# A change to a kernel

A Trainium2 kernel in Tile. Each change is traced through the code before it is run; then its result is given, and at the end why.

## The inputs

From the reference program:

~~~python
D_MODEL = 1024
BATCH = 1
SEQ = 256
DEPTH = 1
MEM_LEN = 256
HEAD_DIM = 128
ATTN_HEADS = 6
ATTN_KV_HEADS = 2
ATTN_GROUP = ATTN_HEADS // ATTN_KV_HEADS
WINDOW = 128
BLOCK = 128
ROPE_DIM = HEAD_DIM // 4
ROPE_THETA = 500000.0
LRU_WIDTH = 768
LRU_BLOCKS = 6
LRU_BLOCK_W = LRU_WIDTH // LRU_BLOCKS
CONV_WIDTH = 4
CONV_LEFT = CONV_WIDTH // 2
LRU_C = 8.0
MEM_HEADS = 4
N_BRANCH = 3
PEER_HEADS = 8
PEER_KEYS = 128
PEER_EXPERTS = PEER_KEYS * PEER_KEYS
PEER_QDIM = 256
PEER_HALF = PEER_QDIM // 2
PEER_TOPK = 16
PEER_CHUNK = 128
EPS = 1e-6
NEG_INF = -1e30
ATTN_Q_W = ATTN_HEADS * HEAD_DIM
ATTN_KV_W = ATTN_KV_HEADS * HEAD_DIM
MEM_Q_W = MEM_HEADS * HEAD_DIM
GATE_W = N_BRANCH * D_MODEL
IN_W = ATTN_Q_W + 2 * ATTN_KV_W + 2 * LRU_WIDTH + MEM_Q_W + GATE_W
DEPTH_2 = 2
CHUNK = 64
HEAD_DIM_2 = 64
N_MIX_HEADS = D_MODEL // HEAD_DIM_2
SELF_HEADS = N_MIX_HEADS - MEM_HEADS
SWA_KV_HEADS = 3
SWA_GROUP = SELF_HEADS // SWA_KV_HEADS
WINDOW_CHUNKS = WINDOW // CHUNK
def setup_inputs(seed=0):
    out = dict(first_inputs(seed))
    for name, value in second_inputs(seed + 1).items():
        if name != "x":
            out[name + "_2"] = value
    return out
def setup_inputs(seed=0):
    import zlib
    import numpy as np
    out = dict(_drawn_inputs(seed))
    spreads = {}
    factors = {'g_mix': 2.704,
     'g_mem': 7.698,
     'gate_b': 7.988,
     'attn_sink': 64.0,
     'lru_br': 22.965,
     'lru_bi': 16.587,
     'attn_sinks_2': 8.0,
     'b_router_2': 6.066,
     'g_ffn': 8.0}
    for name, (base, spread) in spreads.items():
        noise = np.random.default_rng([zlib.crc32(name.encode()), seed]).standard_normal(out[name].shape)
        drawn = base * np.exp(spread * noise) if base else spread * noise
        out[name] = __import__('jax').numpy.asarray(drawn.astype(out[name].dtype))
    for name, factor in factors.items():
        out[name] = (out[name] * factor).astype(out[name].dtype)
    return out
~~~

## The kernel

This version passes the check below. Parts that the changes do not touch are left out, as marked.

~~~python
from contextlib import ExitStack
import numpy as np
import concourse.bass as bass
import concourse.tile as tile
from concourse import mybir
F32 = mybir.dt.float32
FR = mybir.dt.float32r
BF = mybir.dt.bfloat16
HF = mybir.dt.float16
I32 = mybir.dt.int32
U32 = mybir.dt.uint32
AF = mybir.ActivationFunctionType
OP = mybir.AluOpType
# ... lines 14 to 16 left out
D = 1024
# ... lines 18 to 36 left out
def constants():
    i = np.arange(128)
    blocks = [np.eye(128), np.broadcast_to(i[None, :], (128, 128))]
    pa = np.zeros((128, 128))
    pb = np.zeros((128, 128))
# ... lines 42 to 57 left out
    tri = (i[:, None] < i[None, :]).astype(np.float64)
# ... lines 59 to 121 left out
class Stream:
    def __init__(self, nc, pool, nraw, nhl):
        self.nc = nc
        self.items, self.pos, self.nl, self.ns = [], 0, 0, 0
        self.raws, self.split, self.held = {}, {}, None
        self.clock = 0
        self.still, self.late = False, []
        self.free = {"raw": [], "hl": []}
        self.extend(pool, nraw, nhl, None, "b")
    def extend(self, pool, nraw, nhl, limit, tag):
        for i in range(nraw):
            self.free["raw"].append((-1, limit, pool, f"raw{tag}{i}"))
        for i in range(nhl):
            self.free["hl"].append((-1, limit, pool, f"w{tag}{i}"))
    def add(self, key, ap, lo=0, hi=None):
        for i in range(lo, ap.shape[0] if hi is None else hi):
            self.items.append((key, ap[i], ap.shape[2]))
    def end(self, key):
        return max(i for i, t in enumerate(self.items) if t[0] == key) + 1
# ... lines 141 to 177 left out
    def lows(self, most=99):
        for h, l, r, n, rf in self.late[:most]:
            self.nc.vector.tensor_sub(l[:, :n], r[:, :n], h[:, :n].bitcast(F32))
            self._give("raw", rf)
        self.late = self.late[most:]
    def load(self):
        did = False
        while self.nl < len(self.items) and self._load():
            did = True
        return did
    def ahead(self):
        while True:
            did = self.load()
            if self.ns < self.nl and self._split():
                did = True
            if not did:
                return
# ... lines 195 to 217 left out
    for n, _ in enumerate(main):
# ... lines 219 to 228 left out
    for _ in main:
# ... lines 230 to 237 left out
def run(g):
    for _ in g:
        pass
class Stop(Exception):
    pass
class Pools(ExitStack):
    def __exit__(self, *e):
        super().__exit__(None, None, None)
        return False
def program(ctx, tc, A, out, dbg=None, stop=None, force=False):
    nc = tc.nc
    V, T, G, E = nc.vector, nc.scalar, nc.gpsimd, nc.tensor
    def dump(name, ap):
        if dbg is not None and name in dbg:
            nc.gpsimd.dma_start(dbg[name], ap)
# ... lines 253 to 255 left out
    def pool(stack, name, bufs=1, side=None):
        kw = {} if side is None else {"side": side}
        return stack.enter_context(tc.tile_pool(name=name, bufs=bufs, reuse_waits="tile", **kw))
# ... lines 259 to 265 left out
    st = Stream(nc, strm, 5, 3)
    def pa():
        return psum.tile([128, 512], F32, name="pa")
    def pb():
        return psum.tile([128, 512], F32, name="pb")
# ... lines 271 to 276 left out
    def mm(p, a, b, s, e):
        E.matmul(p, a, b, start=s, stop=e)
# ... lines 279 to 286 left out
    def split_to(h, l, src):
        T.activation(h, src, AF.Copy)
        V.tensor_sub(l, src, h.bitcast(F32))
# ... lines 290 to 335 left out
    def tail_tm(key, nk, R, xh, xl, acc, after, first=True):
        def one(t, k, h, l):
            ts = slice(t * 128, t * 128 + 128)
            for n in range(2):
                s = slice(n * 512, n * 512 + 512)
                mm_tm(acc[t][n], h[:, s], l[:, s], xh(k)[:, ts], xl(k)[:, ts], first and k == 0, k == nk - 1)
        for k in range(nk - R):
            h, l = st.take(key)
            for t in range(2):
                one(t, k, h, l)
            yield
        held = [st.keep(key) for _ in range(R)]
        for t in range(2):
            for i, (h, l, f) in enumerate(held):
                one(t, nk - R + i, h, l)
                if t:
                    st.free_hl(f)
                if i < R - 1:
                    yield
            after(t)
            yield
    xt = resid.tile([128, 2, D], F32, name="xt")
    XH = resid.tile([128, 8, 256], FR, name="XH")
    XL = resid.tile([128, 8, 256], FR, name="XL")
# ... lines 360 to 376 left out
        for _ in range(3):
# ... lines 378 to 382 left out
    def rms_a(src, junk, acc=None):
# ... lines 384 to 396 left out
    def ln_a(x, acc):
        b = small.tile([128, 2, 6], F32, name="bn")
        for n, s in enumerate(HS):
            if acc is not None:
                V.scalar_tensor_tensor(x[:, s], x[:, s], ALPHA, acc[n], op0=OP.mult, op1=OP.add)
            V.bn_stats(b[:, n], x[:, s])
        return b
    def ln_b(x, b, gB, bB, done=None):
        mv = small.tile([128, 2], F32, name="mv")
        V.bn_aggr(mv, b)
        V.tensor_scalar(mv[:, 1:2], mv[:, 1:2], 1e-5, None, op0=OP.add)
        r = rsqrt(mv[:, 1:2], 1)
        for n, s in enumerate(HS):
            V.scalar_tensor_tensor(x[:, s], x[:, s], mv[:, 0:1], gB[:, s], op0=OP.subtract, op1=OP.mult)
            V.scalar_tensor_tensor(x[:, s], x[:, s], r[:, :1], bB[:, s], op0=OP.mult, op1=OP.add)
            if done is not None:
                done(n)
    def boundary(a, b, fm, fill=()):
        hold = {}
        def after(t):
            hold[t] = a(t)
            if t == 0:
                b(0, hold[0])
            else:
                st.still = True
                fm(0)
                b(1, hold[1])
                for g in fill:
                    run(g())
                st.ahead()
                fm(1)
                st.still = False
                st.lows()
        return after
    def log1p(e, s, q, p):
        V.tensor_scalar(q, e, 2.0, None, op0=OP.add)
# ... lines 433 to 438 left out
        V.scalar_tensor_tensor(p, p, 1.0, s, op0=OP.add, op1=OP.mult)
        V.tensor_scalar(p, p, 2.0, None, op0=OP.mult)
# ... lines 441 to 476 left out
    def attention(tp, heads, mode, scale, finish, tri=False, mask=None, sinkb=None, cumq=None, ncum=None, lag=2):
# ... lines 478 to 491 left out
        def s2(h):
# ... lines 493 to 504 left out
            if mode == "win":
# ... lines 506 to 508 left out
                V.tensor_copy(s3_[:, :, 256:257], sinkb[:, None, h:h + 1].to_broadcast([128, 2, 1]))
# ... lines 510 to 512 left out
            elif mode == "swa":
                V.scalar_tensor_tensor(sc[:, :128], p[:, :128], scale, mask[:, :128], op0=OP.mult, op1=OP.add)
                V.scalar_tensor_tensor(sc[:, 129:385], p[:, 128:384], scale, mask[:, 128:384], op0=OP.mult, op1=OP.add)
                V.tensor_copy(sc[:, 128:386:257], sinkb[:, h:h + 1].to_broadcast([128, 2]))
# ... lines 517 to 530 left out
            for i in range(2):
                T.activation(es[i], src[i], AF.Exp, bias=mx[:, i:i + 1], scale=esc, accum_out=den[:, i:i + 1])
            P[h] = es, den
        def s3(h):
            es, den = P[h]
            V.reciprocal(den, den)
# ... lines 537 to 539 left out
        def s4(h):
            es = P.pop(h)[0]
            p = pa()
            blocks = [(0, 0), (1, 0)] + ([] if tri else [(0, 1)]) + [(1, 1)]
            for n_, (qt, kt) in enumerate(blocks):
                E.transpose(p[:, n_ * 128:n_ * 128 + 128], es[qt][:, kt * 128:kt * 128 + 128], ident)
            t = tp.tile([128, 512], F32, name="pt", bufs=2)
            if h % 2:
                T.activation(t[:, :W], p[:, :W], AF.Copy)
# ... lines 549 to 551 left out
        def s5(h):
            t = PT.pop(h)
            hd = heads[h]
            if hd["first"]:
                po[0] = pa()
            p = po[0][hd["base"]:hd["base"] + hd["d"], :256]
            mm(p, hd["v"](0), t[:, :256], True, False)
            if tri:
                mm(p[:, 128:], hd["v"](1), t[:, 256:384], False, True)
            else:
                mm(p, hd["v"](1), t[:, 256:], False, True)
# ... lines 563 to 605 left out
    st.add("kv1v", A["w_kv2v1"])
# ... lines 607 to 610 left out
    st.add("wo21", A["w_o21"])
# ... lines 612 to 616 left out
    def kvm_k(l, mh, ml):
        dst = misc[:, l * 1024:l * 1024 + 512]
        yield from lin_fm(f"kv{l}k", (0,), mh, ml, lambda m, p: T.activation(dst, p, AF.Copy))
    def kvm_v(l, mh, ml):
        def ev(accs):
            for t in range(2):
                T.activation(misc[:, l * 1024 + 512 + t * 256:l * 1024 + 768 + t * 256], accs[t][0][0], AF.Copy)
        yield from lin_tm(f"kv{l}v", 8, 4, 256, mh, ml, lambda: [[(pa()[:, :256], 0, 256)] for t in range(2)], ev)
    km2 = [misc[:, l * 1024:l * 1024 + 512].rearrange("p (m t) -> p m t", m=2) for l in range(2)]
    vm2 = [misc[:, l * 1024 + 512:l * 1024 + 1024].rearrange("p (a b) -> p a b", a=2) for l in range(2)]
    with Pools() as pha:
# ... lines 628 to 635 left out
        catH = pA.tile([128, 16, 256], FR, name="catH")
        catL = pA.tile([128, 16, 256], FR, name="catL")
# ... lines 638 to 642 left out
        phl = Pools()
        pha.push(lambda *e: phl.close())
        pl = pool(phl, "pl")
        xpad = pl.tile([128, 6, 260], F32, name="xpad")
        xc = pl.tile([128, 6, 256], F32, name="xc")
        rg = pl.tile([128, 2, 6, 256], F32, name="rg")
        ig = pl.tile([128, 2, 6, 256], F32, name="ig")
        gl = pl.tile([128, 6, 256], F32, name="gl")
        tz = [flat(xpad)[:, :1536].rearrange("p (a b) -> p a b", a=6), pl.tile([128, 6, 256], F32, name="tz")]
# ... lines 652 to 655 left out
        nc.sync.dma_start(xt[:, 0], A["x"][:, 0])
        nc.scalar.dma_start(xt[:, 1], A["x"][:, 1])
        nc.scalar.dma_start(gB[0], rows(A["gmix"], D))
        ident = load_const(const, "ident", nc.scalar)
        st.load()
# ... lines 661 to 663 left out
        C, Sn, rope_work = rope_tables(pA, A["pos"], 0, flat(gl), "ra")
        perm = load_const(pA, "perma")
        iota = load_const(const, "iota")
        G.memset(xpad[:, :, 0:2], 0.0)
        G.memset(xpad[:, :, 258:260], 0.0)
        ss = small.tile([128, 2, 2], F32, name="ss2")
        for t in range(2):
            for n, s in enumerate(HS):
                T.activation(hn[t][:, s], xt[:, t, s], AF.Square, accum_out=ss[:, t, n:n + 1])
        for i in range(2):
            nc.scalar.dma_start(mt[:, i], A["mem"][:, i])
        nc.scalar.dma_start(gB[1], rows(A["gmem"], D))
        v2 = small.tile([128, 2], F32, name="rv2")
        V.tensor_add(v2, ss[:, :, 0], ss[:, :, 1])
        V.tensor_scalar(v2, v2, 1.0 / D, 1e-6, op0=OP.mult, op1=OP.add)
        r = rsqrt(v2, 2)
        for t in range(2):
            for s in HS:
                V.scalar_tensor_tensor(hn[t][:, s], xt[:, t, s], r[:, t:t + 1], gB[0][:, s], op0=OP.mult, op1=OP.mult)
            to_fm(hn[t], t, XH, XL)
# ... lines 684 to 688 left out
        def ev_xl(m, p):
            T.activation(xpad[:, m:m + 2, 2:258], p.rearrange("p (m t) -> p m t", m=2), AF.Copy)
        def conv(m):
            for i in (m, m + 1):
                T.activation(xc[:, i], xpad[:, i, 0:256], AF.Identity, scale=cw[:, i:i + 1], bias=cb[:, i:i + 1])
# ... lines 694 to 704 left out
        weave(lin_fm("xl", range(0, 6, 2), XH, XL, ev_xl), (mem_in(), 1.0, 0))
        for t in range(2):
            to_fm(hn[2 + t], t, mh, ml)
        def lru():
            c8 = pl.tile([128, 12], F32, name="c8")
            n8 = pl.tile([128, 12], F32, name="n8")
            ab = pl.tile([128, 12], F32, name="ab")
            lg = [pl.tile([128, 12], F32, name=f"lg{i}") for i in range(3)]
            V.scalar_tensor_tensor(ab, lam, -1.0, lam, op0=OP.mult, op1=OP.max)
            T.activation(ab, ab, AF.Exp, scale=-1.0)
# ... lines 715 to 718 left out
            for d in range(2):
                for kind, dst, b in ((0, rg, br), (1, ig, bi)):
                    for h in range(0, 6, 2):
                        p = pa()
                        for i in range(2):
                            mm(p[:, i * 256:i * 256 + 256], lw[:, (d * 2 + kind) * 6 + h + i], xc[:, h + i], True, True)
                        for i in range(2):
                            c = d * 6 + h + i
                            T.activation(dst[:, d, h + i], p[:, i * 256:i * 256 + 256], AF.Sigmoid, bias=b[:, c:c + 1])
                        yield
                if d == 0:
                    log1p(ab, *lg)
                    V.tensor_scalar(n8, lam, -1.0, 0.0, op0=OP.mult, op1=OP.max)
                    V.tensor_add(n8, n8, lg[2])
                    V.tensor_scalar(c8, n8, -8.0, None, op0=OP.mult)
                    V.tensor_scalar(n8, n8, 8.0, None, op0=OP.mult)
                G.tensor_mul(ig[:, d], ig[:, d], xc)
            for d in range(2):
                for h in range(6):
                    c = d * 6 + h
                    T.activation(tz[d][:, h], rg[:, d, h], AF.Tanh, scale=n8[:, c:c + 1])
                    T.activation(rg[:, d, h], rg[:, d, h], AF.Exp, scale=c8[:, c:c + 1])
                    if h % 2:
                        yield
                for h in range(0, 6, 2):
                    p = pa()
# ... lines 745 to 750 left out
            for d in range(2):
                for q in (slice(0, 3), slice(3, 6)):
# ... lines 753 to 763 left out
            for q in (slice(0, 3), slice(3, 6)):
# ... lines 765 to 768 left out
                split_to(catH[:, 6:12][:, q], catL[:, 6:12][:, q], ig[:, 0, q])
                yield
        def copy_to(dst):
            return lambda m, p: T.activation(flat(dst[:, m:m + 2]), p, AF.Copy)
        later = []
        def ev_qk(m, p):
            T.activation(flat(qk[:, m:m + 2]), p, AF.Copy)
            later.append(lambda: rope(qk, m, 2, perm, C, Sn, tmpA))
        def ev_kvv(accs):
            for t in range(2):
                T.activation(vm[:, t], accs[t][0][0], AF.Copy)
        def ev_v(accs):
            for t in range(2):
                T.activation(va[:, t], accs[t][0][0], AF.Copy)
        def acc1(n):
            return lambda: [[(pb()[:, :n], 0, n)] for t in range(2)]
        blk_m = Blocks("mrg")
        def gates(mp):
            gt = gts[mp % 2]
            for b in range(3):
                p = pa()
                for i in range(2):
                    fm_tile(p[:, i * 256:i * 256 + 256], blk_m, 8, XH, XL)
                    if i == 0:
                        yield
                for i in range(2):
                    c = b * 8 + mp * 2 + i
                    T.activation(gt[:, b, i], p[:, i * 256:i * 256 + 256], AF.Identity, bias=vec[:, c:c + 1])
                yield
        def fin(o):
            return lambda h, p: split_to(catH[:, o + h], catL[:, o + h], p)
# ... lines 800 to 807 left out
        main = chain(lin_fm("kvk", (0, 2), mh, ml, copy_to(km)),
                     lin_tm("kvv", 8, 2, 512, mh, ml, acc1(512), ev_kvv),
                     lin_fm("qk", (6,), XH, XL, ev_qk),
                     lin_tm("v", 8, 4, 256, XH, XL, acc1(256), ev_v),
                     lin_fm("qk", (0, 2, 4), XH, XL, ev_qk),
                     lin_fm("qm", (0, 2), XH, XL, copy_to(qm)),
                     lin_fm("gl", (0, 2, 4), XH, XL, copy_to(gl)),
# ... lines 815 to 817 left out
        run(lru_)
        run(att_)
        dump("qk", qk)
        dump("lru", ig[:, 0])
        phl.close()
        dump("cat", catH.bitcast(F32))
        phase_end("mix")
        p1 = pool(pha, "p1m")
        mgH = p1.tile([128, 8, 256], FR, name="mgH")
        mgL = p1.tile([128, 8, 256], FR, name="mgL")
        st.extend(p1, 1, 2, st.end("wo"), "m")
        def proj(mp):
            gf = gts[mp % 2].rearrange("p b m t -> p b (m t)")
            T.activation(flat(gf), flat(gf), AF.Sigmoid)
            pp = [pb(), pb(), pb()]
# ... lines 833 to 839 left out
            G.tensor_add(gf[:, 0], gf[:, 0], gf[:, 1])
            V.tensor_add(gf[:, 0], gf[:, 0], gf[:, 2])
            split_to(flat(mgH[:, mp * 2:mp * 2 + 2]), flat(mgL[:, mp * 2:mp * 2 + 2]), gf[:, 0])
        for mp in range(4):
            proj(mp)
            if mp + 2 < 4:
                run(gates(mp + 2))
        acc = [[pb(), pb()] for _ in range(2)]
        hn = [flat(qk[:, i * 4:i * 4 + 4]) for i in range(2)]
        gB = flat(qm)
        nc.gpsimd.dma_start(gB, rows(A["gffn"], D))
        run(tail_tm("wo", 8, 4, lambda k: mgH[:, k], lambda k: mgL[:, k], acc,
                    boundary(lambda t: rms_a(xt[:, t], hn[t], acc[t]),
                             lambda t, ss: rms_b(xt[:, t], ss, gB, hn[t]),
                             lambda t: to_fm(hn[t], t, XH, XL))))
        dump("x1", xt)
        phase_end("x1")
    ph1, ph0 = Pools(), Pools()
    ctx.push(lambda *e: ph1.close())
    ctx.push(lambda *e: ph0.close())
    act = [None, pool(ph1, "pR", side="right").tile([128, 64, 256], F32, name="act1")]
# ... lines 861 to 866 left out
    nc.gpsimd.dma_start(x1d, xt)
    taken = {}
    def scratch(name, n, dt=F32, bufs=1):
        if name not in taken:
            o = sum(v[1] * v[2] for v in taken.values())
            taken[name] = [o, n, bufs, 0]
            assert o + n * bufs <= 40 * 256
        t = taken[name]
        o = t[0] + (t[3] % bufs) * n
# ... lines 876 to 880 left out
    def top16(src, val, idx):
        rest = [scratch("mrep", 256, bufs=4)[:, :a.shape[1]] for a in src]
# ... lines 883 to 889 left out
        for a, v, i, r in z:
            V.max_index(i[:, :8], v[:, :8], a)
# ... lines 892 to 895 left out
        for a, v, i, r in z:
            V.max_index(i[:, 8:], v[:, 8:], r)
        yield
    io16 = scratch("io16", 128, BF).rearrange("p (a b) -> p a b", b=16)
    def routing():
        V.tensor_copy(io16, iota[:, :16, None].to_broadcast([128, 16, 16]))
        for tt in range(2):
            t = slice(tt * 128, tt * 128 + 128)
            tv = c3(scratch("tv", 256))
            tu = c3(scratch("tu", 256, U32))
            ti = c3(scratch("ti", 128, BF))
            for c in range(4):
                p = pa()
                for i in range(4):
                    hp = c * 4 + i
                    mm(p[:, i * 128:i * 128 + 128], qf[:, hp, t], keys[:, hp], True, True)
# ... lines 912 to 917 left out
            bu = c3(scratch("bu", 128, U32))
            for h in range(0, 8, 2):
                cand = [c3(scratch("cand", 256, bufs=4)) for _ in range(2)]
                for i in range(2):
                    V.tensor_tensor(cand[i], tv[:, 2 * (h + i), :, None].to_broadcast([128, 16, 16]),
                                    tv[:, 2 * (h + i) + 1, None, :].to_broadcast([128, 16, 16]), op=OP.add)
# ... lines 924 to 927 left out
            V.tensor_tensor(gs, bv, bv[:, :, 0:1].to_broadcast([128, 8, 16]), op=OP.subtract)
            T.activation(gs, gs, AF.Exp)
            sel = [c3(scratch(f"sel{i}", 128)) for i in range(2)]
            jb = [c3(scratch(f"jb{i}", 64, BF)) for i in range(2)]
            iu = [c3(scratch(f"iu{i}", 128, U32)) for i in range(2)]
# ... lines 933 to 938 left out
            V.reciprocal(sm, sm)
            V.tensor_tensor(gs, gs, sm[:, :, None].to_broadcast([128, 8, 16]), op=OP.mult)
            yield
            for w in range(2):
                for h in (0, 4):
                    eq = scratch("eq", 512, BF, bufs=2).rearrange("p (h j k) -> p h j k", h=4, j=16)
                    V.tensor_tensor(eq, io16[:, None].to_broadcast([128, 4, 16, 16]),
                                    jb[w][:, h:h + 4, None, :].to_broadcast([128, 4, 16, 16]), op=OP.is_equal)
                    yield
                    yield
                    V.tensor_tensor(eq, eq, ti[:, 2 * h + w:2 * h + 8:2, :, None].to_broadcast([128, 4, 16, 16]), op=OP.mult)
# ... lines 950 to 954 left out
            for _ in range(7):
                yield
            p = pa()
            for i, src in enumerate((sel[0], sel[1], gs)):
                E.transpose(p[:, i * 128:i * 128 + 128], flat(src), ident)
            T.activation(idT[:, :, t], p[:, :384].rearrange("p (a b) -> p a b", a=3), AF.Copy)
            yield
    rt = routing()
    weave(lin_fm("pq", range(0, 16, 2), XH, XL, lambda m, p: T.activation(flat(qf[:, m:m + 2]), p, AF.Copy)),
          (rt, 2.7, 8))
    def u_phase(half):
        blk = Blocks("u")
        for k in range(0, 64, 2):
            p = pa()
            for i in range(2):
                fm_tile(p[:, i * 256:i * 256 + 256], blk, 8, XH, XL)
# ... lines 971 to 975 left out
    run(rt)
    dump("idT", idT)
# ... lines 978 to 980 left out
    V.tensor_copy(io8, iota[:, :, None].to_broadcast([128, 128, 8]))
# ... lines 982 to 985 left out
    oha = [xt[:, 0, i * 512:i * 512 + 512].bitcast(HF).rearrange("p (k t) -> p k t", t=8) for i in range(2)]
    ohc = [ap.bitcast(HF).rearrange("p (q k t) -> p q k t", q=2, t=8) for ap in (xt[:, 1, 0:512], misc[:, 0:512])]
    ohb = [xt[:, 1, i:i + 256].bitcast(HF).rearrange("p (k t) -> p k t", t=8) for i in (512, 768)]
    def g_phase(half):
        def prep(n):
            t = slice(n * 8, n * 8 + 8)
            a, b, c = oha[n % 2], ohb[n % 2], ohc[n % 2]
            V.tensor_tensor(b, io8[:, half * 64:half * 64 + 64], ib[:, 0, None, t].to_broadcast([128, 64, 8]),
                            op=OP.is_equal)
            V.tensor_tensor(a, io8, ib[:, 1, None, t].to_broadcast([128, 128, 8]), op=OP.is_equal)
            for i in range(2):
                V.tensor_tensor(c[:, i], b, gp[:, i, None, t].to_broadcast([128, 64, 8]), op=OP.mult)
        prep(0)
        yield
        for n in range(32):
# ... lines 1001 to 1004 left out
            p = pa()
            for i in range(8):
                for q in range(2):
                    mm(p[:, i * 64:i * 64 + 64], a[:, :, i], c[:, q, :, i], q == 0, q == 1)
# ... lines 1009 to 1012 left out
    def v_parts(half):
        done = set()
        def need(k):
            for q in (k, k + 1):
                if q < 32 and q not in done:
                    done.add(q)
                    s = (q % 4) * 2
                    split_to(XH[:, s:s + 2], XL[:, s:s + 2], act[half][:, q * 2:q * 2 + 2])
        return need
    def v_phase(half, R, after):
        need = v_parts(half)
        def part(X):
            def f(k):
                need(k // 2)
                return X[:, k % 8]
            return f
        if half == 0:
            vacc.extend([[pb(), pb()] for _ in range(2)])
        for k in range(64 - R):
            need(k // 2)
            h, l = st.take("vt")
            for t in range(2):
                v_mm(half, k, t, h, l)
            yield
        held = [st.keep("vt") for _ in range(R)]
        for t in range(2 if R else 0):
            for i, (h, l, f) in enumerate(held):
                need((64 - R + i) // 2)
                v_mm(half, 64 - R + i, t, h, l)
                if t:
                    st.free_hl(f)
                yield
            after(t)
    def v_mm(half, k, t, h, l):
        ts = slice(t * 128, t * 128 + 128)
        for n in range(2):
            s = slice(n * 512, n * 512 + 512)
            mm_tm(vacc[t][n], h[:, s], l[:, s], XH[:, k % 8, ts], XL[:, k % 8, ts],
                  half == 0 and k == 0, half == 1 and k == 63)
    g0, g1 = g_phase(0), g_phase(1)
    weave(u_phase(1), (g0, 1.05))
    run(g0)
    dump("act0", act[0])
    weave(v_phase(0, 0, None), (g1, 1.04))
    run(g1)
    nc.gpsimd.dma_start(xt, x1d)
    ph0.close()
    c2 = pool(ctx, "c2")
    st.extend(pool(ctx, "strmc"), 2, 1, len(st.items), "c")
# ... lines 1062 to 1068 stand in the diff
    C2, Sn2, rope_work2 = rope_tables(c3_, A["pos2"], 1, bBt, "rb")
    cmask = load_const(c3_, "cmask")
    fmask = load_const(c3_, "fmask")
    tri = load_const(c2, "tri")
    permb = load_const(c3_, "permb")
    sink2 = c3_.tile([128, 12], F32, name="sink2")
    nc.gpsimd.dma_start(sink2, rows(A["sink2"], 12))
    phm = Pools()
    ctx.push(lambda *e: phm.close())
    pm2 = pool(phm, "pm2")
    mh2 = pm2.tile([128, 8, 256], FR, name="mh2")
    ml2 = pm2.tile([128, 8, 256], FR, name="ml2")
    m2 = misc.rearrange("p (k t) -> p k t", k=8)
    nc.gpsimd.dma_start(m2, A["mem2"])
    def ln_load(i):
        for dst, j in ((gBt, 2 * i), (bBt, 2 * i + 1)):
            nc.gpsimd.dma_start(dst, rows(A["ln"], D, j))
    def prepare():
        for _ in range(8):
            yield
        rope_work2()
        yield
        for i in range(4):
            s = slice(i * 2, i * 2 + 2)
            split_to(mh2[:, s], ml2[:, s], m2[:, s])
            yield
    def fm_x(t):
        to_fm(xt[:, t], t, XH, XL)
    prep_ = prepare()
    def rms_end(t):
        ss = rms_a(xt[:, t], bBt, vacc[t])
        return ss
    weave(v_phase(1, 4, boundary(rms_end, lambda t, ss: rms_b(xt[:, t], ss, gBt, xt[:, t]), fm_x,
                                 (lambda: kvm_k(0, mh2, ml2), lambda: kvm_v(0, mh2, ml2)))), (prep_, 0.5))
    run(prep_)
    ph1.close()
    ln_load(0)
    dump("xb", xt[:, 0])
    phase_end("peer")
    def ln_after(acc, nxt, fill=(), fm=fm_x):
        def b(t, st_):
            ln_b(xt[:, t], st_, gBt, bBt)
            if t and nxt is not None:
                ln_load(nxt)
        return boundary(lambda t: ln_a(xt[:, t], acc[t]), b, fm, fill)
# ... lines 1114 to 1121 left out
    with Pools() as ph:
        p2 = pool(ph, "p2")
        t2 = pool(ph, "t2", 2)
        qs = p2.tile([128, 10, 256], F32, name="qs")
        vs = p2.tile([128, 2, 256], F32, name="vs")
        kx = p2.tile([128, 256], F32, name="kx")
        cH = p2.tile([128, 8, 256], FR, name="cH")
        cL = p2.tile([128, 8, 256], FR, name="cL")
        def ev_s(m, p):
            T.activation(flat(qs[:, m:m + 2]), p, AF.Copy)
            if m < 8:
                later.append(lambda: rope(qs, m, 2, permb, C2, Sn2, t2))
            if m == 6:
                later.append(swap_k)
        def swap_k():
            T.activation(kx[64:128], qs[0:64, 6], AF.Copy)
            T.activation(kx[0:64], qs[64:128, 6], AF.Copy)
        def ev_sv(accs):
            for t in range(2):
                T.activation(vs[:, t], accs[t][0][0], AF.Copy)
# ... lines 1142 to 1153 left out
        def fin2(o):
            return lambda h, p: split_to(cH[:, o + h // 2], cL[:, o + h // 2], p)
        att_ = chain(attention(t2, heads, "swa", 0.125, fin2(0), tri=True, mask=cmask, sinkb=sink2),
                     attention(t2, cross_heads(qs[:, 8:10], 0), "mem", 0.125, fin2(6)))
        main = chain(lin_fm("s", (6,), XH, XL, ev_s),
                     lin_tm("sv", 8, 4, 256, XH, XL, acc1(256), ev_sv),
                     lin_fm("s", (0, 2, 4, 8), XH, XL, ev_s))
        weave(deferred(main, later), (att_, 1.0, 7))
        dump("qs", qs)
        run(att_)
        dump("cat0", cH.bitcast(F32))
        acc = [[pb(), pb()] for _ in range(2)]
        run(tail_tm("wo20", 8, 4, lambda k: cH[:, k], lambda k: cL[:, k], acc,
                    ln_after(acc, 1, (lambda: kvm_k(1, mh2, ml2),))))
        dump("ln0", xt[:, 0])
    phase_end("swa")
    with Pools() as ph:
        p2 = pool(ph, "p2", 2)
        blk = Blocks("ffn")
        acc = [[pb(), pb()] for _ in range(2)]
        gq = {}
        def ff_mm(m, t, h, l):
            ts = slice(t * 128, t * 128 + 128)
            for n in range(2):
                s = slice(n * 512, n * 512 + 512)
                mm_tm(acc[t][n], h[:, s], l[:, s], gq[m][0][:, ts], gq[m][1][:, ts], m == 0, m == NF - 1)
        for m in range(NF):
            p = pa()
            for i in range(2):
                fm_tile(p[:, i * 256:i * 256 + 256], blk, 8, XH, XL, m + i == 0)
            sg = p2.tile([128, 256], F32, name="sg")
            T.activation(sg, p[:, :256], AF.Silu)
            V.tensor_mul(sg, p[:, 256:], sg)
            gq[m] = (p2.tile([128, 256], FR, name="gh", bufs=6), p2.tile([128, 256], FR, name="glo", bufs=6))
            split_to(*gq[m], sg)
            if m >= LAG:
                h, l = st.take("ffn")
                for t in range(2):
                    ff_mm(m - LAG, t, h, l)
        held = [st.keep("ffn") for _ in range(LAG)]
        after = ln_after(acc, 2, (lambda: kvm_v(1, mh2, ml2),))
        for t in range(2):
            for i, (h, l, f) in enumerate(held):
                ff_mm(NF - LAG + i, t, h, l)
                if t:
                    st.free_hl(f)
# ... lines 1200 to 1213 stand in the diff
        bf = p2.tile([12, 1], F32, name="bf")
        nc.gpsimd.dma_start(wf, A["w_ff"])
        nc.gpsimd.dma_start(bf, A["bfg"])
        split_to(wfH, wfL, wf)
        fl, fa, ls, lq, lp, cum, ncum = (p2.tile([12, 256], F32, name=n) for n in ("fl", "fa", "ls", "lq", "lp", "cum", "ncum"))
        cumq = p2.tile([128, 2, 12], F32, name="cumq")
        def forget():
            p = pa()[:12, :256]
            for k in range(8):
                mm_fm(p, wfH[:, k], wfL[:, k], XH[:, k], XL[:, k], k == 0, k == 7)
            V.tensor_scalar(fl, p, bf, None, op0=OP.add)
            V.scalar_tensor_tensor(fa, fl, -1.0, fl, op0=OP.mult, op1=OP.max)
            T.activation(fa, fa, AF.Exp, scale=-1.0)
            yield
            log1p(fa, ls, lq, lp)
            yield
            V.tensor_scalar(fl, fl, 0.0, None, op0=OP.min)
            V.tensor_sub(fl, fl, lp)
            V.memset(fa, 1.0)
            V.tensor_tensor_scan(cum, fa, fl, 0.0, op0=OP.mult, op1=OP.add)
            V.tensor_scalar(ncum, cum, -1.0, None, op0=OP.mult)
            dump("cum", cum)
            yield
            p = pa()
            for t in range(2):
                E.transpose(p[:, t * 16:t * 16 + 12], cum[:, t * 128:t * 128 + 128], ident[:12, :12])
            V.tensor_copy(cumq, p[:, :32].rearrange("p (a b) -> p a b", a=2)[:, :, :12])
            yield
        def ev_f(m, p):
            T.activation(flat(qf[:, m:m + 2]), p, AF.Copy, scale=0.125 if m < 6 else 1.0)
        def ev_fv(accs):
            for t in range(2):
                T.activation(vf[:, t, :512], accs[t][0][0], AF.Copy)
                V.tensor_copy(vf[:, t, 512:], accs[t][1][0])
        heads = []
        for h in range(12):
            b = (h % 2) * 64
            heads.append(dict(q=qf[b:b + 64, h // 2], k=qf[b:b + 64, 6 + h // 2],
                              v=(lambda kt, h=h: vf[:, kt, h * 64:h * 64 + 64]), base=b, d=64,
                              first=h % 2 == 0, last=h % 2 == 1))
        def fin3(o):
            return lambda h, p: split_to(cH[:, o + h // 2], cL[:, o + h // 2], p)
        att_ = chain(attention(t2, heads, "fox", 1.0, fin3(0), tri=True, mask=fmask, cumq=cumq, ncum=ncum),
                     attention(t2, cross_heads(qf[:, 12:14], 1), "mem", 0.125, fin3(6)))
        main = chain(lin_fm("f", (6, 8, 10), XH, XL, ev_f),
                     lin_tm("fv", 8, 1, 768, XH, XL,
                            lambda: [[(pb(), 0, 512), (pb()[:, :256], 512, 256)] for t in range(2)], ev_fv),
# ... lines 1261 to 1359 stand in the diff
        cni = p2.tile([128, 1], I32, name="cni")
        def gather(p, ks, dm):
            for t in range(2):
                mm(p, xnH[:, t, ks], dm[:, t], t == 0, False)
                mm(p, xnL[:, t, ks], dm[:, t], False, t == 1)
        def returns(tp, dm, e, n):
            dt = tp.tile([128, n, 256], FR, name=f"dt{n}")
            sg = tp.tile([128, 2], F32, name="sgt")
            for i in range(n):
                d = dm[:, :, i * 128:i * 128 + 128].bitcast(F32)
                p = pa()
                for t in range(2):
                    E.transpose(p[:, t * 128:t * 128 + 128], d[:, t], ident)
                for t in range(2):
                    mm(p[:, 256:257], d[:, t], Gt[:, t, e + i:e + i + 1], t == 0, t == 1)
                V.tensor_copy(dt[:, i], p[:, :256])
                V.tensor_copy(sg[:, i:i + 1], p[:, 256:257])
                way[e + i] = dt[:, i], sg[:, i:i + 1]
        def dispatch(e):
            if e:
                for t in range(2):
                    one_hot(dm0, e, t)
            gh, glo = X2[(e // 2) % 2]
            yield
            for k in range(0, 8, 2):
                p = pa()
                for i in range(2):
                    gather(p[:, i * 256:i * 256 + 256], slice((k + i) * 128, (k + i) * 128 + 128), dm0)
                split_to(flat(gh[:, k:k + 2]), flat(glo[:, k:k + 2]), p)
                if e == 0:
                    st.lows(1)
                yield
            returns(t2, dm0, e, 2)
            yield
        way = {}
        yH, yL = (p2.tile([128, D], FR, name=n) for n in ("yH", "yL"))
        def scaled(e, yp, n, yH, yL):
            sg = way[e][1]
            T.activation(yH[:, HS[n]], yp[n], AF.Copy, scale=sg)
            V.scalar_tensor_tensor(yL[:, HS[n]], yp[n], sg, yH[:, HS[n]].bitcast(F32), op0=OP.mult, op1=OP.subtract)
        def back(e, t, n, yH, yL):
            p = pa()
            d = way[e][0][:, t * 128:t * 128 + 128]
            mm(p, d, yH[:, HS[n]], True, False)
            mm(p, d, yL[:, HS[n]], False, True)
            V.tensor_add(xt[:, t, HS[n]], p, xt[:, t, HS[n]])
# ... lines 1406 to 1413 left out
        run(dispatch(0))
        for t in range(2):
            V.tensor_scalar(xt[:, t], xt[:, t], ALPHA, None, op0=OP.mult)
        def overflow():
            p = pa()
            mm(p[:, :8], ones, Mk[:, 0], True, False)
            mm(p[:, :8], ones, Mk[:, 1], False, True)
# ... lines 1421 to 1425 left out
            with tc.If(rv > (0 if force else 128)):
                with Pools() as pho:
# ... lines 1428 to 1430 left out
                    def load(e, c):
                        nc.gpsimd.dma_start(raw, A["w_e"][e * 66 + c])
                    for e in range(NE):
                        one_hot(dm0, e, 0, 128, 1)
                        one_hot(dm0, e, 1, 128, 1)
                        for k in range(8):
                            p = pa()[:, :128]
                            gather(p, slice(k * 128, k * 128 + 128), dm0[:, :, :128])
                            V.tensor_copy(xg[:, k], p)
                        returns(po, dm0, e, 1)
                        yp = [pb(), pb()]
                        for j in range(11):
                            p = pa()
                            for c in range(4):
                                load(e, j * 6 + c)
                                for i in range(2):
                                    mm(p, xg[:, c * 2 + i], raw[:, i * 512:i * 512 + 512], c + i == 0, c + i == 4)
# ... lines 1448 to 1450 left out
                            p = pa()
                            for i in range(2):
                                E.transpose(p[:, i * 128:i * 128 + 128], sl[:, i * 128:i * 128 + 128], ident)
                            gT = po.tile([128, 256], F32, name="gTo")
                            V.tensor_copy(gT, p[:, :256])
                            for i in range(2):
                                load(e, j * 6 + 4 + i)
                                for n in range(2):
                                    mm(yp[n], gT[:, i * 128:i * 128 + 128], raw[:, n * 512:n * 512 + 512],
                                       j + i == 0, j == 10 and i == 1)
                        run(combine(e, yp))
            way.update(main_way)
        yps = {}
        def in_mm(e, j, mid):
            gh, glo = X2[(e // 2) % 2]
            es = slice((e % 2) * 128, (e % 2) * 128 + 128)
            p = pa()
            for c in range(4):
                h, l = st.take("e")
                for i in range(2):
                    k = c * 2 + i
                    s = slice(i * 512, i * 512 + 512)
# ... lines 1473 to 1475 left out
            sl = t2.tile([128, 256], F32, name="sl")
# ... lines 1477 to 1479 left out
        def turn(sl):
            p = pa()
            for i in range(2):
                E.transpose(p[:, i * 128:i * 128 + 128], sl[:, i * 128:i * 128 + 128], ident)
            aH = t2.tile([128, 256], FR, name="aH")
            aL = t2.tile([128, 256], FR, name="aL")
            split_to(aH, aL, p[:, :256])
            return aH, aL
        def out_mm(e, j, a):
            if j == 0:
                yps[e] = [pb(), pb()]
            for i in range(2):
                h, l = st.take("e")
                for n in range(2):
                    f = slice(i * 128, i * 128 + 128)
                    mm_tm(yps[e][n], h[:, HS[n]], l[:, HS[n]], a[0][:, f], a[1][:, f], j + i == 0, j == 10 and i == 1)
        pend, last, disp = None, None, None
        for n in range(NE * 11):
# ... lines 1498 to 1500 left out
            if n:
                pe, pj = divmod(n - 1, 11)
                if n == 12:
                    run(pend)
# ... lines 1505 to 1510 left out
                elif pend is not None and next(pend, "end") == "end":
# ... lines 1512 to 1515 left out
            if disp is not None and next(disp, "end") == "end":
# ... lines 1517 to 1519 left out
        held = [st.keep("e") for _ in range(2)]
        for n in range(2):
            for i, (h, l, f) in enumerate(held):
                fs = slice(i * 128, i * 128 + 128)
                mm_tm(yp[n], h[:, HS[n]], l[:, HS[n]], a[0][:, fs], a[1][:, fs], False, i == 1)
            scaled(e, yp, n, yH, yL)
        for t in range(2):
            for n in range(2):
                back(e, t, n, yH, yL)
            ln_b(xt[:, t], ln_a(xt[:, t], None), gBt, bBt,
                 lambda n, t=t: nc.sync.dma_start(out[t * 128:t * 128 + 128, HS[n]], xt[:, t, HS[n]]))
def kernel(**inputs):
    import concourse.bacc as bacc
    from concourse.bass_utils import run_bass_kernel_spmd
    arrays = layout({k: np.asarray(v) for k, v in inputs.items()})
    nc = bacc.Bacc("TRN2", target_bir_lowering=False, num_devices=1)
    A = {k: nc.dram_tensor(k, v.shape, mybir.dt.from_np(v.dtype), kind="ExternalInput").ap() for k, v in arrays.items()}
    out = nc.dram_tensor("out_0_dram", (S, D), F32, kind="ExternalOutput").ap()
    with tile.TileContext(nc) as tc, ExitStack() as ctx:
        program(ctx, tc, A, out)
    r = run_bass_kernel_spmd(nc, [arrays], core_ids=[0])
    return r.results[0]["out_0_dram"].reshape(1, S, D)
~~~

## The check

Each version is built for the chip and then run in the instruction-level simulator with its race detector on. The run must end, and the outputs must be finite and agree with the reference within bounds. A version can fail by a data race, a semaphore race, a deadlock, NaN or inf, wrong values, a read of memory that it has not written, or a refusal by the build. The simulator fills memory that was never written with NaN and refuses most reads of bytes that still belong to an earlier tile. Tile gives a tile its slot at its first write; tiles of one tag take their slots in the order in which the code first writes them, while other ready work may be reordered; a deadlock over slots is found when the kernel is built. The race detector takes semaphore waits and drains, with what follows from them, as order. Queue order serves between TensorE's matmuls and transposes, except in the row-tile case below; on another engine it does not order a compute instruction's write after an earlier compute instruction's read, whatever the distance. It also counts as data races, when nothing orders them, two engines on one PSUM bank and 32-partition quadrant, reads included; two matmuls from different row tiles of one tiling mode into one bank and quadrant; and two Pool instructions in which different Q7 cores both read or both write the same 16 partitions, the cores being counted from each operand's start partition. A wait on an engine's compute instruction covers its earlier compute instructions. Most reads of SBUF or PSUM bytes last written under another tensor's name are refused, padding included.

## Change 1, to the kernel above

~~~diff
--- before.py
+++ after.py
@@ -1062,7 +1062,9 @@
     phd = Pools()
     ctx.push(lambda *e: phd.close())
     c3_ = pool(phd, "c3")
-    st.extend(pool(phd, "strmd"), 0, 2, st.end("wo21"), "d")
+    phs = Pools()
+    ctx.push(lambda *e: phs.close())
+    st.extend(pool(phs, "strmd"), 0, 2, st.end("kv1v"), "d")
     gBt = c2.tile([128, D], F32, name="gB")
     bBt = c2.tile([128, D], F32, name="bB")
     nc.gpsimd.dma_start(gBt, rows(A["gfin"], D))
@@ -1200,14 +1202,20 @@
             after(t)
         dump("ln1", xt[:, 0])
     phm.close()
+    phs.close()
     phase_end("ffn")
+    pr = pool(ctx, "pr", side="right")
+    phx = Pools()
+    ctx.push(lambda *e: phx.close())
     with Pools() as ph:
         p2 = pool(ph, "p2")
         t2 = pool(ph, "t2", 2)
+        pc = pool(phx, "pc", side="right")
+        st.extend(pool(phx, "strmx", side="right"), 0, 2, st.end("wo21"), "x")
         qf = p2.tile([128, 14, 256], F32, name="qf")
         vf = p2.tile([128, 2, 768], F32, name="vf")
-        cH = p2.tile([128, 8, 256], FR, name="cH")
-        cL = p2.tile([128, 8, 256], FR, name="cL")
+        cH = pc.tile([128, 8, 256], FR, name="cH")
+        cL = pc.tile([128, 8, 256], FR, name="cL")
         wf = p2.tile([128, 8, 12], F32, name="wf")
         wfH = p2.tile([128, 8, 12], FR, name="wfH")
         wfL = p2.tile([128, 8, 12], FR, name="wfL")
@@ -1261,99 +1269,101 @@
                      lin_fm("f", (0, 2, 4, 12), XH, XL, ev_f))
         weave(main, (forget(), 0.5, 0), (att_, 1.0, 16))
         run(att_)
-        dump("cat1", cH.bitcast(F32))
-        acc = [[pb(), pb()] for _ in range(2)]
-        pr = pool(ctx, "pr", side="right")
-        wr = pr.tile([128, 8, 8], F32, name="wr")
-        wrH = pr.tile([128, 8, 8], FR, name="wrH")
-        wrL = pr.tile([128, 8, 8], FR, name="wrL")
-        brt = pr.tile([8, 1], F32, name="brt")
-        nc.gpsimd.dma_start(wr, A["w_r"])
-        nc.gpsimd.dma_start(brt, A["brt"])
-        split_to(wrH, wrL, wr)
-        ones = pr.tile([128, 128], F32, name="ones")
-        G.memset(ones, 1.0)
-        Mk = pr.tile([128, 2, 8], F32, name="Mk")
-        Gt = pr.tile([128, 2, 8], F32, name="Gt")
-        pos = pr.tile([128, 2, 8], F32, name="pos")
-        xnH = pr.tile([128, 2, D], FR, name="xnH")
-        xnL = pr.tile([128, 2, D], FR, name="xnL")
-        pen = pr.tile([128, 2, 8], F32, name="pen")
-        dm0 = pr.tile([128, 2, 256], FR, name="dm0")
-        def one_hot(dm, e, t, off=0, n=2):
-            for i in range(n):
-                o = dm[:, t, i * 128:i * 128 + 128]
-                if off:
-                    V.tensor_scalar(o, iota, float(off), pos[:, t, e + i:e + i + 1], op0=OP.add, op1=OP.is_equal)
-                else:
-                    V.tensor_scalar(o, iota, pos[:, t, e + i:e + i + 1], None, op0=OP.is_equal)
-        lg = {}
-        def logits(t):
-            fm_x(t)
-            ts = slice(t * 128, t * 128 + 128)
-            pl = lg[t] = pa()
-            for i, (w, x) in enumerate(((wrH, XH), (wrL, XH), (wrH, XL))):
-                for k in range(8):
-                    mm(pl[:8, :128], w[:, k], x[:, k, ts], i + k == 0, i == 2 and k == 7)
-            T.activation(xnH[:, t], xt[:, t], AF.Copy)
-            G.tensor_sub(xnL[:, t], xt[:, t], xnH[:, t].bitcast(F32))
-            lf = pr.tile([8, 128], F32, name="lf", bufs=2)
-            T.activation(lf, pl[:8, :128], AF.Identity, bias=brt)
-            E.transpose(pl[:, 128:136], lf, ident[:8, :8])
-        m8 = pr.tile([128, 2, 8], F32, name="m8")
-        u8 = pr.tile([128, 2, 8], U32, name="u8")
-        M1 = pr.tile([128, 2, 8], F32, name="M1")
-        M2 = pr.tile([128, 2, 8], F32, name="M2")
-        ge = pr.tile([128, 4, 2], F32, name="ge")
-        def choose():
-            for t in range(2):
-                l = lg[t][:, 128:136]
-                V.max(m8[:, t], l)
-                V.max_index(u8[:, t], m8[:, t], l)
-                V.tensor_scalar(M1[:, t], iota[:, :8], u8[:, t, 0:1], None, op0=OP.is_equal)
-                V.scalar_tensor_tensor(Mk[:, t], iota[:, :8], u8[:, t, 1:2], M1[:, t], op0=OP.is_equal, op1=OP.add)
-                V.tensor_scalar(pen[:, t], Mk[:, t], -4096.0, 4096.0, op0=OP.mult, op1=OP.add)
-            pt = pa()
-            mm(pt[:, 0:8], tri, Mk[:, 0], True, True)
-            mm(pt[:, 8:16], ones, Mk[:, 0], True, False)
-            mm(pt[:, 8:16], tri, Mk[:, 1], False, True)
-            V.tensor_sub(ge[:, 0], m8[:, :, 1], m8[:, :, 0])
-            T.activation(ge[:, 1], ge[:, 0], AF.Exp)
-            for t in range(2):
-                V.tensor_add(pos[:, t], pt[:, t * 8:t * 8 + 8], pen[:, t])
-                one_hot(dm0, 0, t)
-        def gate():
-            V.tensor_scalar(ge[:, 2], ge[:, 1], 1.0, None, op0=OP.add)
-            V.tensor_sub(M2, Mk, M1)
-            V.reciprocal(ge[:, 2], ge[:, 2])
-            V.tensor_mul(ge[:, 3], ge[:, 1], ge[:, 2])
-            V.tensor_mul(M1, M1, ge[:, 2, :, None].to_broadcast([128, 2, 8]))
-            V.tensor_mul(M2, M2, ge[:, 3, :, None].to_broadcast([128, 2, 8]))
-            V.tensor_add(Gt, M1, M2)
-        hold = {}
-        def after(t):
-            hold[t] = ln_a(xt[:, t], acc[t])
-            if t == 0:
-                ln_b(xt[:, 0], hold[0], gBt, bBt)
-                return
-            st.still = True
-            logits(0)
-            ln_b(xt[:, 1], hold[1], gBt, bBt)
-            logits(1)
-            ln_load(3)
-            choose()
-            st.ahead()
-            st.lows(1)
-            gate()
-            st.still = False
-        run(tail_tm("wo21", 8, 4, lambda k: cH[:, k], lambda k: cL[:, k], acc, after))
-        dump("ln2", xt[:, 0])
+    dump("cat1", cH.bitcast(F32))
+    phd.close()
+    st.extend(pool(ctx, "strm2"), 10, 0, len(st.items), "e")
+    st.load()
+    acc = [[pb(), pb()] for _ in range(2)]
+    wr = pr.tile([128, 8, 8], F32, name="wr")
+    wrH = pr.tile([128, 8, 8], FR, name="wrH")
+    wrL = pr.tile([128, 8, 8], FR, name="wrL")
+    brt = pr.tile([8, 1], F32, name="brt")
+    nc.gpsimd.dma_start(wr, A["w_r"])
+    nc.gpsimd.dma_start(brt, A["brt"])
+    split_to(wrH, wrL, wr)
+    ones = pr.tile([128, 128], F32, name="ones")
+    G.memset(ones, 1.0)
+    Mk = pr.tile([128, 2, 8], F32, name="Mk")
+    Gt = pr.tile([128, 2, 8], F32, name="Gt")
+    pos = pr.tile([128, 2, 8], F32, name="pos")
+    xnH = pr.tile([128, 2, D], FR, name="xnH")
+    xnL = pr.tile([128, 2, D], FR, name="xnL")
+    pen = pr.tile([128, 2, 8], F32, name="pen")
+    dm0 = pr.tile([128, 2, 256], FR, name="dm0")
+    def one_hot(dm, e, t, off=0, n=2):
+        for i in range(n):
+            o = dm[:, t, i * 128:i * 128 + 128]
+            if off:
+                V.tensor_scalar(o, iota, float(off), pos[:, t, e + i:e + i + 1], op0=OP.add, op1=OP.is_equal)
+            else:
+                V.tensor_scalar(o, iota, pos[:, t, e + i:e + i + 1], None, op0=OP.is_equal)
+    lg = {}
+    def logits(t):
+        fm_x(t)
+        ts = slice(t * 128, t * 128 + 128)
+        pl = lg[t] = pa()
+        for i, (w, x) in enumerate(((wrH, XH), (wrL, XH), (wrH, XL))):
+            for k in range(8):
+                mm(pl[:8, :128], w[:, k], x[:, k, ts], i + k == 0, i == 2 and k == 7)
+        T.activation(xnH[:, t], xt[:, t], AF.Copy)
+        G.tensor_sub(xnL[:, t], xt[:, t], xnH[:, t].bitcast(F32))
+        lf = pr.tile([8, 128], F32, name="lf", bufs=2)
+        T.activation(lf, pl[:8, :128], AF.Identity, bias=brt)
+        E.transpose(pl[:, 128:136], lf, ident[:8, :8])
+    m8 = pr.tile([128, 2, 8], F32, name="m8")
+    u8 = pr.tile([128, 2, 8], U32, name="u8")
+    M1 = pr.tile([128, 2, 8], F32, name="M1")
+    M2 = pr.tile([128, 2, 8], F32, name="M2")
+    ge = pr.tile([128, 4, 2], F32, name="ge")
+    def choose():
+        for t in range(2):
+            l = lg[t][:, 128:136]
+            V.max(m8[:, t], l)
+            V.max_index(u8[:, t], m8[:, t], l)
+            V.tensor_scalar(M1[:, t], iota[:, :8], u8[:, t, 0:1], None, op0=OP.is_equal)
+            V.scalar_tensor_tensor(Mk[:, t], iota[:, :8], u8[:, t, 1:2], M1[:, t], op0=OP.is_equal, op1=OP.add)
+            V.tensor_scalar(pen[:, t], Mk[:, t], -4096.0, 4096.0, op0=OP.mult, op1=OP.add)
+        pt = pa()
+        mm(pt[:, 0:8], tri, Mk[:, 0], True, True)
+        mm(pt[:, 8:16], ones, Mk[:, 0], True, False)
+        mm(pt[:, 8:16], tri, Mk[:, 1], False, True)
+        V.tensor_sub(ge[:, 0], m8[:, :, 1], m8[:, :, 0])
+        T.activation(ge[:, 1], ge[:, 0], AF.Exp)
+        for t in range(2):
+            V.tensor_add(pos[:, t], pt[:, t * 8:t * 8 + 8], pen[:, t])
+            one_hot(dm0, 0, t)
+    def gate():
+        V.tensor_scalar(ge[:, 2], ge[:, 1], 1.0, None, op0=OP.add)
+        V.tensor_sub(M2, Mk, M1)
+        V.reciprocal(ge[:, 2], ge[:, 2])
+        V.tensor_mul(ge[:, 3], ge[:, 1], ge[:, 2])
+        V.tensor_mul(M1, M1, ge[:, 2, :, None].to_broadcast([128, 2, 8]))
+        V.tensor_mul(M2, M2, ge[:, 3, :, None].to_broadcast([128, 2, 8]))
+        V.tensor_add(Gt, M1, M2)
+    hold = {}
+    def after(t):
+        hold[t] = ln_a(xt[:, t], acc[t])
+        if t == 0:
+            ln_b(xt[:, 0], hold[0], gBt, bBt)
+            return
+        st.still = True
+        logits(0)
+        ln_b(xt[:, 1], hold[1], gBt, bBt)
+        logits(1)
+        ln_load(3)
+        choose()
+        st.ahead()
+        st.lows(1)
+        gate()
+        st.still = False
+    run(tail_tm("wo21", 8, 4, lambda k: cH[:, k], lambda k: cL[:, k], acc, after))
+    dump("ln2", xt[:, 0])
     phase_end("fox")
-    phd.close()
+    phx.close()
     with Pools() as ph:
-        p2 = pool(ph, "p2")
-        t2 = pool(ph, "t2", 2)
-        st.extend(pool(ph, "strm2"), 11, 0, len(st.items), "e")
+        p2 = pool(ph, "p2", side="right")
+        t2 = pool(ph, "t2", 2, side="right")
+        st.extend(pool(ph, "strm3"), 1, 0, len(st.items), "f")
         st.load()
         X2 = [(XH, XL), (p2.tile([128, 8, 256], FR, name="X2H"), p2.tile([128, 8, 256], FR, name="X2L"))]
         cnt = p2.tile([128, 1], F32, name="cnt")
~~~

### Trace

**Step 1. Hunks in diff order.**
- Hunk 1: `strmd` (two hl pairs) moves from `phd` into a new stack `phs`, and its limit falls from `st.end("wo21")` to `st.end("kv1v")`.
- Hunk 2a: `phs.close()` is added after `phm.close()`. `pr` (right side) now opens before the fox phase, and a stack `phx` is made.
- Hunk 2b: `pc` and `strmx` (two hl pairs, limit `st.end("wo21")`) open on the right. `cH` and `cL` move from `p2` to `pc`.
- Hunk 3a: the `wo21` tail, router, `logits`, `choose` and `gate` are dedented out of the `with`. Before them come `phd.close()`, a `strm2` pool of 10 raws on `ctx`, and `st.load()`.
- Hunk 3b: `phx.close()` replaces `phd.close()`. The expert `p2` and `t2` go to the right, and `strm3` adds one raw instead of eleven.

**Step 2. Left stack order.** Does each close take the top pool?
- Opened on the left: `c2`, `strmc`, `c3`, `strmd`, `pm2`, then the per-phase `p2`/`t2`.
- After ffn, `p2` is gone through the `with`. `phm.close()` removes `pm2`, then `phs.close()` removes `strmd`, leaving `c3` on top.
- Fox puts `p2`, `t2` above it, and the `with` removes both. `phd.close()` then removes `c3`.
- `strm2` lands on `strmc`, and later `strm3` on `strm2`. `strm3` leaves with `ph`; `strm2` leaves with `ctx`.

Every left close is last in, first out.

**Step 3. Right stack order.**
- `ph1.close()` has already removed `pR`. `pr` opens, then `pc`, then `strmx`.
- `phx.close()` removes `strmx`, then `pc`, before the expert `p2`, `t2` open above `pr`.
- A right pool closing while a later left pool stays open could be a new situation. It is not: `ph1.close()` closes `pR` after `c2`, `strmc`, `c3` and `pm2` opened on the left, and the sides are separate.
- `pr` receives its tiles after `pc` has opened above it. The same pattern appears where `tri` is loaded into `c2` after `c3` opened, and where `p2` tiles follow the opening of `t2`.

**Step 4. Is anything in `c3` read after `phd.close()`?** `c3` holds `inv`, `sgn`, `C2`, `Sn2`, `cmask`, `fmask`, `permb`, `sink2`. Their readers are `rope_work2()`, `rope(...)` and `attention(...)`, and `run(att_)` has exhausted the last. The moved code reads `gBt`, `bBt`, `tri` from `c2`, `ident` and `iota` from `const`, and `XH`, `XL`, `xt` from `resid`. None of them lives in `c3`, `p2` or `t2`.

**Step 5. Are `cH`, `cL` alive and fully written for the tail?** `fin3(0)` with h = 1, 3, ..., 11 writes chunks 0..5, each chunk with both halves, 0..63 and 64..127. `fin3(6)` with h = 1 and 3 writes chunks 6 and 7. The tail reads `cH[:, k]` for k = 0..7 while `phx` is still open, since `phx.close()` comes after `run(tail_tm("wo21", ...))`. The bytes are current under the same tile names.

**Step 6. Can a `strmd` slot be held past `phs.close()`?**
- The limit admits only items up to the last `kv1v`.
- `kvm_v(1, mh2, ml2)` is the fill of the ffn `after(1)` and runs to exhaustion.
- The four or more kept ffn tiles are freed by `st.free_hl(f)` in the t = 1 loop, before `after(1)`.
- `st.ahead()` then splits items of "f", whose index lies past the limit, so only the 3 + 1 unlimited pairs can serve.

The body of `_split` is left out. The earlier extension with `st.end("wo")` into `p1m`, closed with `pha`, relies on the same limit argument. No `strmd` pair survives.

**Step 7. hl pairs in fox and its tail.** Fox starts with 4 pairs and gains `wx0`, `wx1`, making 6. The last four `wo21` items are kept, leaving two pairs. At t = 1 the four are freed before `after(1)`. `strmx` pairs cannot take "e" items, because their limit is `st.end("wo21")`, so nothing in `strmx` is live at `phx.close()`.

**Step 8. Deferred subtractions.** Could 10 extra raws let `st.ahead()` queue more `late` entries than are drained? With `st.still = True`, each split needs an hl pair, and only four unlimited ones exist. At most 4 entries appear. `st.lows(1)` drains one, and `dispatch(0)` calls `st.lows(1)` at k = 0, 2, 4, 6, which is four more. Five calls cover four entries before the first expert `st.take("e")`.

**Step 9. The early `st.load()`.**
- The ten `rawe` tiles lie where `c3`, `p2`, `t2` were.
- Their DMAs must wait for attention readers and writers of those bytes. Tile places waits for released memory, and all those instructions precede the load in program order.
- Could a load block something attention needs? Everything attention needs was issued before this point, so no cycle forms. A later raw reuse waits for a subtraction already emitted, because the slot is returned only by `_give`.
- The DMA page says that queue placement does not order DMAs. The order here comes from semaphore waits instead.

**Step 10. Space.**
- Fox: the same tiles as before are present (`c3`, two hl pairs, `p2` contents, `t2`, `pr`), only on different sides. The total is equal.
- Tail: 40 KiB for `strm2`, 16 for `pc`, 16 for `strmx`, plus `pr`. This is 72 KiB beside `pr`.
- Expert phase: 44 KiB of raws as before, plus `X2H`/`X2L` 16, `yH`/`yL` 8, and at least `dt2` 4 and `sl`, `aH`, `aL` 6. This is 78 KiB or more beside the same `pr`, and the old code fitted it.

The tail stays below that peak. The overflow pool's lines are left out; the total around it is unchanged, as 10 + 1 raws equal 11.

**Step 11. PSUM and engines.** `acc` still takes four `pb` tiles after attention, and `pa` users keep their order. In `logits` the zero-region and row-tile situation is untouched, since the matmuls, partitions and flags are only dedented. `G.memset(ones, 1.0)` and `G.tensor_sub` each work on partitions from 0 with 128 lanes, so each Q7 core keeps its own 16 partitions. No operand changes memory kind.

**Step 12. Names.** `phs`, `phx` and `pc` are new. `pr` is bound before its first tile, and `acc`, `hold`, `lg`, `one_hot` remain function locals that the expert phase can see. Unseen lines might reuse `pc`, but the pool is registered in its stack at once, so rebinding the name would matter only before `cH` and `cL` are made a few printed lines later.

**Step 13. Weighing.** No fault was found. The riskiest new access is the `strm2` load into bytes left by `c3`, `p2` and `t2`; it is closed by `run(att_)` and `phd.close()` preceding the `st.extend(...)` and by the release waits. The second is `cH` in the tail, closed by `phx.close()` coming after it. The residual risk is in the unseen slot chooser and in side-stack rules. The forecast is that the version will pass.

Verdict before the run: it passes the check (chance of passing: 88 in 100).

### Result

The version passed the check.

## Why change 1 passed

A near version was refused by the build:

~~~text
ValueError: Not enough space for pool "strmx" with 16 kb per partition, max_allocated=0 in MemoryType.SB. There was 4.28125 kb per partition left
  Pool allocated at kernel.py:258
  line 1545, in kernel: with tile.TileContext(nc) as tc, ExitStack() as ctx:
~~~

From that version to this one:

~~~diff
--- before.py
+++ after.py
@@ -1063,5 +1063,7 @@
     ctx.push(lambda *e: phd.close())
     c3_ = pool(phd, "c3")
-    st.extend(pool(phd, "strmd"), 0, 2, st.end("kv1v"), "d")
+    phs = Pools()
+    ctx.push(lambda *e: phs.close())
+    st.extend(pool(phs, "strmd"), 0, 2, st.end("kv1v"), "d")
     gBt = c2.tile([128, D], F32, name="gB")
     bBt = c2.tile([128, D], F32, name="bB")
@@ -1201,4 +1203,5 @@
         dump("ln1", xt[:, 0])
     phm.close()
+    phs.close()
     phase_end("ffn")
     pr = pool(ctx, "pr", side="right")
~~~

The place that decided between the two versions is SBUF space in the fox phase. `strmx` adds two hl pairs; its message gives their size as 16 KiB per partition. `st.extend(pool(phs, "strmd"), 0, 2, st.end("kv1v"), "d")` followed by `phs.close()` after ffn frees an equal 16 KiB just before.

In the near version `strmd` sat in `phd`, whose close comes only after the fox attention. Both extensions would then be live together, and the build found 4.28125 KiB left for 16, a shortfall of 11.71875 KiB. Returning `strmd` makes 20.28125 KiB available, so 4.28125 KiB remain after `strmx`. `pr`, already open by then, was formerly opened beside the same fox pools.

The close is also sound in order and in time: `pm2` lies above `strmd` and goes first through `phm.close()`, and the lowered limit keeps later weights out of pairs about to disappear. The last user, `kvm_v(1, mh2, ml2)`, runs inside ffn. The deciding rule, that all open pools must fit together, comes from the build message and the pool code.

The trace in hindsight. Steps 2, 6 and 10 decided it: `strmd` is on top when closed, holds nothing by then, and "The total is equal" in fox. The trace did not say that fox would have been 11.71875 KiB short without `phs.close()`. The recounts hold: 40 + 16 + 16 = 72 KiB, 44 + 16 + 8 + 4 + 6 = 78 KiB, and five drains for at most four late entries. Steps 6 to 8 rested on the unseen bodies of `_split`, `keep` and `free_hl`; step 6 also guessed the kept tiles, as the value of `LAG` and the body of `lin_tm` are left out. The pass settles these doubts and the side-stack order for the build and the simulator only; a chip was not run.

To carry over. When a staging pool is moved to a later phase or the other side of SBUF, check that its predecessor closes before the new one opens, that its limit keeps later items out, and that it is the top pool when closed.
